# A change to a kernel

A Trainium2 kernel in Tile. Each change is traced through the code before it is run; then its result is given, and at the end why.

## The reference

~~~python
import numpy as np
def setup_inputs():
    B, S, N, D = (16, 4096, 2048, 512)
    return {'x': np.random.randn(B, S, D).astype(np.float32), 'indices': np.sort(np.stack([np.random.choice(S, N, replace=False) for _ in range(B)]), axis=1).astype(np.int64), 'w': np.random.randn(D, D).astype(np.float32)}
def reference(x, indices, w):
    B, S, D = x.shape
    N = indices.shape[1]
    b_idx = np.arange(B)[:, None]
    gathered = x[b_idx, indices, :].copy()
    cs = np.cumsum(gathered, axis=1)
    return np.matmul(cs, w).astype(np.float32)
import numpy as _np_drawn
_drawn = setup_inputs
def setup_inputs():
    _np_drawn.random.seed(137565180)
    return _drawn()
~~~

## The kernel

This version passes the check below.

~~~python
from contextlib import ExitStack
import concourse.bass as bass
import concourse.tile as tile
from concourse import bass_utils, mybir
from concourse.masks import make_identity
from concourse._compat import with_exitstack
P = 128
FP32 = mybir.dt.float32
FP16 = mybir.dt.float16
U32 = mybir.dt.uint32
@with_exitstack
def kernel_body(
    ctx: ExitStack,
    tc: tile.TileContext,
    x: bass.AP,
    indices: bass.AP,
    w: bass.AP,
    out: bass.AP,
):
    nc = tc.nc
    B, S, D = x.shape
    N = indices.shape[1]
    R = 2
    Q = P // R
    DC = D // P
    NT = N // P
    T = B * NT
    FIRST = 2
    AHEAD = 44
    assert D == 512 and N % (R * P) == 0 and T % P == 0
    x_flat = x.rearrange("b s d -> (b s) d")
    const = ctx.enter_context(tc.tile_pool(name="const", bufs=1))
    gp = ctx.enter_context(tc.tile_pool(name="gp", bufs=AHEAD + 4))
    csp = ctx.enter_context(tc.tile_pool(name="csp", bufs=5))
    outp = ctx.enter_context(tc.tile_pool(name="outp", bufs=10))
    psA = ctx.enter_context(tc.tile_pool(name="psA", bufs=3, space=bass.MemoryType.PSUM))
    psB = ctx.enter_context(tc.tile_pool(name="psB", bufs=5, space=bass.MemoryType.PSUM))
    ctx.enter_context(tc.manual_schedule())
    idx_first = const.tile([P, FIRST, 2], U32)
    with nc.allow_non_contiguous_dma(reason="a few indices, one per partition"):
        nc.sync.dma_start(
            out=idx_first[:],
            in_=indices[0, 0 : FIRST * P].bitcast(U32).rearrange("(t p w) -> p t w", p=P, w=2),
        )
    KI = T // P
    idx_rows = indices.bitcast(U32).rearrange("b (t q) -> (b t) q", q=2 * P)
    idx64 = const.tile([P, KI, 2 * P], U32)
    for k in range(KI):
        nc.sync.dma_start(out=idx64[:, k, :], in_=idx_rows[k * P : (k + 1) * P, :])
    w32 = const.tile([P, DC, D], FP32)
    nc.sync.dma_start(out=w32[:], in_=w.rearrange("(c p) d -> p c d", p=P))
    ut = const.tile([P, R, Q], FP16)
    nc.gpsimd.memset(ut[:], 1.0)
    nc.gpsimd.affine_select(
        out=ut[:],
        in_=ut[:],
        compare_op=mybir.AluOpType.is_ge,
        fill=0.0,
        base=0,
        pattern=[[1, R], [R, Q]],
        channel_multiplier=-1,
    )
    ident = const.tile([P, P], FP32)
    make_identity(nc, ident[:])
    idxf = const.tile([P, KI, P], FP32)
    idxg = const.tile([P, KI, P], U32)
    w16 = const.tile([P, DC, D], FP16)
    g16s, cst, obs = {}, {}, {}
    def gather(t):
        g16s[t] = gp.tile([P, D], FP16, name="g16")
        ap = idx_first[:, t, 0:1] if t < FIRST else idxg[:, t // P, t % P : t % P + 1]
        nc.gpsimd.indirect_dma_start(
            out=g16s[t][:],
            out_offset=None,
            in_=x_flat,
            in_offset=bass.IndirectOffsetOnAxis(ap=ap, axis=0),
            element_offset=(t // NT) * S * D,
        )
    def cumsum_tile(t):
        g, r = divmod(t, R)
        if r == 0:
            cst[g] = csp.tile([P, DC, R, P], FP16, name="csT")
        csT = cst[g]
        g16 = g16s.pop(t)
        pa = psA.tile([P, DC, R, Q], FP32, name="pa")
        for c in range(DC):
            nc.tensor.matmul(
                out=pa[:, c],
                lhsT=g16[:, c * P : (c + 1) * P],
                rhs=ut[:],
                start=(c == 0),
                stop=(c == DC - 1),
            )
        dst = csT[:, :, :, r * Q : (r + 1) * Q]
        if t % NT == 0:
            nc.vector.tensor_copy(out=dst, in_=pa[:])
            return
        if r == 0:
            last = cst[g - 1][:, :, R - 1, P - 1 : P]
        else:
            last = csT[:, :, R - 1, r * Q - 1 : r * Q]
        nc.vector.tensor_tensor(
            out=dst,
            in0=pa[:],
            in1=last.unsqueeze(2).broadcast_to([P, DC, R, Q]),
            op=mybir.AluOpType.add,
        )
    def project_tile(t):
        g, r = divmod(t, R)
        if r == 0:
            obs[g] = outp.tile([P, R, D], FP32, name="ob")
        csT = cst[g]
        pb = psB.tile([P, D], FP32, name="pb")
        for c in range(DC):
            nc.tensor.matmul(
                out=pb[:],
                lhsT=csT[:, c, r, :],
                rhs=w16[:, c, :],
                start=(c == 0),
                stop=(c == DC - 1),
            )
        nc.scalar.copy(out=obs[g][:, r, :], in_=pb[:])
        if r == R - 1:
            b, h = divmod(g, NT // R)
            dst = out[b, h * R * P : (h + 1) * R * P, :].rearrange("(p j) d -> p j d", j=R)
            nc.sync.dma_start(out=dst, in_=obs.pop(g)[:])
    for t in range(FIRST):
        gather(t)
    for k in range(KI):
        nc.vector.tensor_copy(out=idxf[:, k, :], in_=idx64[:, k, 0::2])
        idx_ps = psB.tile([P, P], FP32, name="idx_ps", tag="pb")
        nc.tensor.transpose(out=idx_ps[:], in_=idxf[:, k, :], identity=ident[:])
        nc.vector.tensor_copy(out=idxg[:, k, :], in_=idx_ps[:])
    for t in range(FIRST, AHEAD):
        gather(t)
    nc.scalar.copy(out=w16[:], in_=w32[:])
    LAG = R
    for t in range(T + LAG):
        if t + AHEAD < T:
            gather(t + AHEAD)
        if t < T:
            cumsum_tile(t)
        if t >= LAG:
            project_tile(t - LAG)
_INS = ['x', 'indices', 'w']
_OUTS = [((16, 2048, 512), 'float32')]
def kernel(**inputs):
    import numpy as _np
    import concourse.bacc as _bacc
    import concourse.tile as _tile
    from concourse import mybir as _mybir
    from concourse.bass_utils import run_bass_kernel_spmd as _run
    nc = _bacc.Bacc("TRN2", target_bir_lowering=False, num_devices=1)
    arrays, args = {}, []
    for name in _INS:
        a = _np.ascontiguousarray(inputs[name])
        if a.dtype.kind in "iu":
            a = a.astype(_np.int64)
        arrays[f"in_{name}_dram"] = a
        args.append(nc.dram_tensor(f"in_{name}_dram", a.shape, _mybir.dt.from_np(a.dtype), kind="ExternalInput").ap())
    for i, (shape, dtype) in enumerate(_OUTS):
        dt = _mybir.dt.from_np(_np.dtype(dtype))
        args.append(nc.dram_tensor(f"out_{i}_dram", shape, dt, kind="ExternalOutput").ap())
    with _tile.TileContext(nc) as tc:
        kernel_body(tc, *args)
    r = _run(nc, [arrays], core_ids=[0])
    got = tuple(r.results[0][f"out_{i}_dram"] for i in range(len(_OUTS)))
    return got[0]
~~~

## The check

Each version is built for the chip and then run in the instruction-level simulator with its race detector on. The run must end, and the outputs must be finite and agree with the reference within bounds. A version can fail by a data race, a semaphore race, a deadlock, NaN or inf, wrong values, a read of memory that it has not written, or a refusal by the build. The simulator fills memory that was never written with NaN and refuses most reads of bytes that still belong to an earlier tile. Tile gives a tile its slot at its first write; tiles of one tag take their slots in the order in which the code first writes them, while other ready work may be reordered; a deadlock over slots is found when the kernel is built.

## Change 1, to the kernel above

~~~diff
--- before.py
+++ after.py
@@ -2,12 +2,19 @@
 import concourse.bass as bass
 import concourse.tile as tile
 from concourse import bass_utils, mybir
-from concourse.masks import make_identity
 from concourse._compat import with_exitstack
 P = 128
 FP32 = mybir.dt.float32
 FP16 = mybir.dt.float16
 U32 = mybir.dt.uint32
+class Lane:
+    def __init__(self, eng):
+        self.eng = eng
+        self.seen = {}
+    def need(self, sem, value):
+        if value > 0 and self.seen.get(sem.num, 0) < value:
+            self.eng.wait_ge(sem, value)
+            self.seen[sem.num] = value
 @with_exitstack
 def kernel_body(
     ctx: ExitStack,
@@ -25,32 +32,153 @@
     DC = D // P
     NT = N // P
     T = B * NT
-    FIRST = 2
-    AHEAD = 44
+    G = T // R
+    GB = NT // R
+    KI = T // P
+    FIRST = R
+    NG = 16
+    NH = 3
+    NA = 4
+    NB = 2
+    NC = 4
+    NO = 8
+    AH = 2
     assert D == 512 and N % (R * P) == 0 and T % P == 0
     x_flat = x.rearrange("b s d -> (b s) d")
     const = ctx.enter_context(tc.tile_pool(name="const", bufs=1))
-    gp = ctx.enter_context(tc.tile_pool(name="gp", bufs=AHEAD + 4))
-    csp = ctx.enter_context(tc.tile_pool(name="csp", bufs=5))
-    outp = ctx.enter_context(tc.tile_pool(name="outp", bufs=10))
-    psA = ctx.enter_context(tc.tile_pool(name="psA", bufs=3, space=bass.MemoryType.PSUM))
-    psB = ctx.enter_context(tc.tile_pool(name="psB", bufs=5, space=bass.MemoryType.PSUM))
-    ctx.enter_context(tc.manual_schedule())
+    ps = ctx.enter_context(tc.tile_pool(name="ps", bufs=1, space=bass.MemoryType.PSUM))
     idx_first = const.tile([P, FIRST, 2], U32)
+    idx64 = const.tile([P, KI, 2 * P], U32)
+    idxf = const.tile([P, KI, P], FP32)
+    idxg = const.tile([P, KI, P], U32)
+    w32 = const.tile([P, DC, D], FP32)
+    w16 = const.tile([P, DC, D], FP16)
+    ut = const.tile([P, R, Q], FP16)
+    ident = const.tile([P, P], FP32)
+    g32 = [const.tile([P, R, D], FP32, name=f"g32_{i}") for i in range(NG // R)]
+    g16 = [const.tile([P, R, D], FP16, name=f"g16_{i}") for i in range(NH)]
+    cst = [const.tile([P, DC, R, P], FP16, name=f"cst{i}") for i in range(NC)]
+    ob = [const.tile([P, R, D], FP32, name=f"ob{i}") for i in range(NO)]
+    pa = [ps.tile([P, DC, R, Q], FP32, name=f"pa{i}") for i in range(NA)]
+    pb = [ps.tile([P, R, D], FP32, name=f"pb{i}") for i in range(NB)]
+    ctx.enter_context(tc.tile_critical(no_gpsimd_drain=False))
+    def sem(name):
+        return tc.alloc_semaphore(name)
+    s_first, s_w, s_ut, s_wc, s_if, s_pt, s_prep = (
+        sem(f"s_{n}") for n in ("first", "w", "ut", "wc", "if", "pt", "prep")
+    )
+    s_idx = [sem(f"s_idx{k}") for k in range(KI)]
+    s_g = [sem(f"s_g{i}") for i in range(NG)]
+    s_o = [sem(f"s_o{i}") for i in range(NO)]
+    s_c = sem("s_c")
+    s_a = sem("s_a")
+    s_d = sem("s_d")
+    s_b = sem("s_b")
+    s_e = sem("s_e")
+    pool, pe, dve, act, sp = (
+        Lane(e) for e in (nc.gpsimd, nc.tensor, nc.vector, nc.scalar, nc.sync)
+    )
+    def gather(t):
+        g, r = divmod(t, R)
+        pool.need(s_c, g + 1 - NG // R)
+        if t < FIRST:
+            pool.need(s_first, 16)
+            ap = idx_first[:, t, 0:1]
+        else:
+            pool.need(s_prep, t // P + 1)
+            ap = idxg[:, t // P, t % P : t % P + 1]
+        nc.gpsimd.indirect_dma_start(
+            out=g32[g % (NG // R)][:, r, :],
+            out_offset=None,
+            in_=x_flat,
+            in_offset=bass.IndirectOffsetOnAxis(ap=ap, axis=0),
+            element_offset=(t // NT) * S * D,
+        ).then_inc(s_g[t % NG], 16)
+    def cast(g):
+        for t in range(R * g, R * g + R):
+            act.need(s_g[t % NG], 16 * (t // NG + 1))
+        act.need(s_a, R * (g - NH + 1))
+        nc.scalar.copy(out=g16[g % NH][:], in_=g32[g % (NG // R)][:]).then_inc(s_c, 1)
+    def sums(t):
+        g, r = divmod(t, R)
+        pe.need(s_c, g + 1)
+        pe.need(s_ut, 4)
+        pe.need(s_d, t - NA + 1)
+        for c in range(DC):
+            mm = nc.tensor.matmul(
+                out=pa[t % NA][:, c],
+                lhsT=g16[g % NH][:, r, c * P : (c + 1) * P],
+                rhs=ut[:],
+                start=(c == 0),
+                stop=(c == DC - 1),
+            )
+        mm.then_inc(s_a, 1)
+    def carry(t):
+        g, r = divmod(t, R)
+        dve.need(s_b, R * (g - NC + 1))
+        dve.need(s_a, t + 1)
+        dst = cst[g % NC][:, :, :, r * Q : (r + 1) * Q]
+        if t % NT == 0:
+            nc.vector.tensor_copy(out=dst, in_=pa[t % NA][:]).then_inc(s_d, 1)
+            return
+        e = (r - 1) % R
+        last = cst[(t - 1) // R % NC][:, :, R - 1, e * Q + Q - 1 : e * Q + Q]
+        dve.need(s_d, t)
+        nc.vector.tensor_tensor(
+            out=dst,
+            in0=pa[t % NA][:],
+            in1=last.unsqueeze(2).broadcast_to([P, DC, R, Q]),
+            op=mybir.AluOpType.add,
+        ).then_inc(s_d, 1)
+    def project(g, j):
+        pe.need(s_wc, 1)
+        pe.need(s_d, R * (g + 1))
+        pe.need(s_e, g - NB + 1)
+        for c in range(DC):
+            mm = nc.tensor.matmul(
+                out=pb[g % NB][:, j],
+                lhsT=cst[g % NC][:, c, j, :],
+                rhs=w16[:, c, :],
+                start=(c == 0),
+                stop=(c == DC - 1),
+            )
+        mm.then_inc(s_b, 1)
+    def drain(g):
+        act.need(s_o[g % NO], 16 * (g // NO))
+        act.need(s_b, R * (g + 1))
+        nc.scalar.copy(out=ob[g % NO][:], in_=pb[g % NB][:]).then_inc(s_e, 1)
+    def store(g):
+        b, h = divmod(g, GB)
+        dst = out[b, h * R * P : (h + 1) * R * P, :].rearrange("(p j) d -> p j d", j=R)
+        sp.need(s_e, g + 1)
+        nc.sync.dma_start(out=dst, in_=ob[g % NO][:]).then_inc(s_o[g % NO], 16)
     with nc.allow_non_contiguous_dma(reason="a few indices, one per partition"):
         nc.sync.dma_start(
             out=idx_first[:],
             in_=indices[0, 0 : FIRST * P].bitcast(U32).rearrange("(t p w) -> p t w", p=P, w=2),
-        )
-    KI = T // P
+        ).then_inc(s_first, 16)
     idx_rows = indices.bitcast(U32).rearrange("b (t q) -> (b t) q", q=2 * P)
-    idx64 = const.tile([P, KI, 2 * P], U32)
-    for k in range(KI):
-        nc.sync.dma_start(out=idx64[:, k, :], in_=idx_rows[k * P : (k + 1) * P, :])
-    w32 = const.tile([P, DC, D], FP32)
-    nc.sync.dma_start(out=w32[:], in_=w.rearrange("(c p) d -> p c d", p=P))
-    ut = const.tile([P, R, Q], FP16)
-    nc.gpsimd.memset(ut[:], 1.0)
+    for k in range(KI):
+        nc.sync.dma_start(
+            out=idx64[:, k, :], in_=idx_rows[k * P : (k + 1) * P, :]
+        ).then_inc(s_idx[k], 16)
+    nc.sync.dma_start(out=w32[:], in_=w.rearrange("(c p) d -> p c d", p=P)).then_inc(s_w, 16)
+    for g in range(G):
+        store(g)
+    for g in range(G - NO, G):
+        sp.need(s_o[g % NO], 16 * (g // NO + 1))
+    nc.gpsimd.memset(ident[:], 1.0).then_inc(s_ut, 1)
+    nc.gpsimd.memset(ut[:], 1.0).then_inc(s_ut, 1)
+    pool.need(s_ut, 2)
+    nc.gpsimd.affine_select(
+        out=ident[:],
+        in_=ident[:],
+        compare_op=mybir.AluOpType.is_equal,
+        fill=0.0,
+        base=0,
+        pattern=[[-1, P]],
+        channel_multiplier=1,
+    ).then_inc(s_ut, 1)
     nc.gpsimd.affine_select(
         out=ut[:],
         in_=ut[:],
@@ -59,89 +187,41 @@
         base=0,
         pattern=[[1, R], [R, Q]],
         channel_multiplier=-1,
-    )
-    ident = const.tile([P, P], FP32)
-    make_identity(nc, ident[:])
-    idxf = const.tile([P, KI, P], FP32)
-    idxg = const.tile([P, KI, P], U32)
-    w16 = const.tile([P, DC, D], FP16)
-    g16s, cst, obs = {}, {}, {}
-    def gather(t):
-        g16s[t] = gp.tile([P, D], FP16, name="g16")
-        ap = idx_first[:, t, 0:1] if t < FIRST else idxg[:, t // P, t % P : t % P + 1]
-        nc.gpsimd.indirect_dma_start(
-            out=g16s[t][:],
-            out_offset=None,
-            in_=x_flat,
-            in_offset=bass.IndirectOffsetOnAxis(ap=ap, axis=0),
-            element_offset=(t // NT) * S * D,
-        )
-    def cumsum_tile(t):
-        g, r = divmod(t, R)
-        if r == 0:
-            cst[g] = csp.tile([P, DC, R, P], FP16, name="csT")
-        csT = cst[g]
-        g16 = g16s.pop(t)
-        pa = psA.tile([P, DC, R, Q], FP32, name="pa")
-        for c in range(DC):
-            nc.tensor.matmul(
-                out=pa[:, c],
-                lhsT=g16[:, c * P : (c + 1) * P],
-                rhs=ut[:],
-                start=(c == 0),
-                stop=(c == DC - 1),
-            )
-        dst = csT[:, :, :, r * Q : (r + 1) * Q]
-        if t % NT == 0:
-            nc.vector.tensor_copy(out=dst, in_=pa[:])
-            return
-        if r == 0:
-            last = cst[g - 1][:, :, R - 1, P - 1 : P]
-        else:
-            last = csT[:, :, R - 1, r * Q - 1 : r * Q]
-        nc.vector.tensor_tensor(
-            out=dst,
-            in0=pa[:],
-            in1=last.unsqueeze(2).broadcast_to([P, DC, R, Q]),
-            op=mybir.AluOpType.add,
-        )
-    def project_tile(t):
-        g, r = divmod(t, R)
-        if r == 0:
-            obs[g] = outp.tile([P, R, D], FP32, name="ob")
-        csT = cst[g]
-        pb = psB.tile([P, D], FP32, name="pb")
-        for c in range(DC):
-            nc.tensor.matmul(
-                out=pb[:],
-                lhsT=csT[:, c, r, :],
-                rhs=w16[:, c, :],
-                start=(c == 0),
-                stop=(c == DC - 1),
-            )
-        nc.scalar.copy(out=obs[g][:, r, :], in_=pb[:])
-        if r == R - 1:
-            b, h = divmod(g, NT // R)
-            dst = out[b, h * R * P : (h + 1) * R * P, :].rearrange("(p j) d -> p j d", j=R)
-            nc.sync.dma_start(out=dst, in_=obs.pop(g)[:])
-    for t in range(FIRST):
+    ).then_inc(s_ut, 1)
+    for t in range(T):
         gather(t)
     for k in range(KI):
-        nc.vector.tensor_copy(out=idxf[:, k, :], in_=idx64[:, k, 0::2])
-        idx_ps = psB.tile([P, P], FP32, name="idx_ps", tag="pb")
-        nc.tensor.transpose(out=idx_ps[:], in_=idxf[:, k, :], identity=ident[:])
-        nc.vector.tensor_copy(out=idxg[:, k, :], in_=idx_ps[:])
-    for t in range(FIRST, AHEAD):
-        gather(t)
-    nc.scalar.copy(out=w16[:], in_=w32[:])
-    LAG = R
-    for t in range(T + LAG):
-        if t + AHEAD < T:
-            gather(t + AHEAD)
-        if t < T:
-            cumsum_tile(t)
-        if t >= LAG:
-            project_tile(t - LAG)
+        dve.need(s_idx[k], 16)
+        nc.vector.tensor_copy(out=idxf[:, k, :], in_=idx64[:, k, 0::2]).then_inc(s_if, 1)
+    for k in range(KI):
+        pe.need(s_ut, 3)
+        pe.need(s_if, k + 1)
+        nc.tensor.transpose(
+            out=pb[k % NB][:, 0, :P], in_=idxf[:, k, :], identity=ident[:]
+        ).then_inc(s_pt, 1)
+    for k in range(KI):
+        dve.need(s_pt, k + 1)
+        nc.vector.tensor_copy(out=idxg[:, k, :], in_=pb[k % NB][:, 0, :P]).then_inc(s_prep, 1)
+    for t in range(T):
+        carry(t)
+    for t in range(R * AH):
+        sums(t)
+    pe.need(s_prep, KI)
+    for g in range(G):
+        for j in range(R):
+            t = R * (g + AH) + j
+            if t < T:
+                sums(t)
+            project(g, j)
+    cast(0)
+    act.need(s_w, 16)
+    nc.scalar.copy(out=w16[:], in_=w32[:]).then_inc(s_wc, 1)
+    for g in range(1, AH + 1):
+        cast(g)
+    for g in range(G):
+        if g + AH + 1 < G:
+            cast(g + AH + 1)
+        drain(g)
 _INS = ['x', 'indices', 'w']
 _OUTS = [((16, 2048, 512), 'float32')]
 def kernel(**inputs):
~~~

### Trace

1. The diff, hunk by hunk.
- Hunk 1: drops `make_identity`; adds `Lane.need`, which emits `wait_ge` unless the value is 0 or less or already awaited.
- Hunk 2: T=256, G=128, GB=8, KI=2. The pools become fixed rings: `g32` 8 (fp32), `g16` 3, `cst` 4, `ob` 8, `pa` 4, `pb` 2. All work sits in `tile_critical` with hand semaphores. The SP stream holds loads, stores and final waits. Pool builds `ident` and `ut`, counted on `s_ut`.
- Hunk 3: streams for Pool (gathers), DVE (index copies, `carry`), PE (transposes, `sums`, `project`) and ACT (`cast`, `w16`, `drain`). The transposes now land in `pb`.

2. Space. PSUM: `pa` is 4·2·64·4 = 2 KiB, four banks; `pb` is 2·512·4 = 4 KiB, two tiles, four banks. That is 8 of 8 banks. SBUF per partition: `g32` 32, `g16` 6, `cst` 8, `ob` 32, constants about 17, roughly 95 KiB. Semaphores: 7+2+16+8+5 = 38. Everything fits.

3. Operands. The gather is fp32 to fp32; the cast moved to ACT. Each `pb[..][:, j]` is 512 fp32, one bank. `drain` reads both banks of a tile in one instruction, which the Trainium skill (Advanced Engine Details and Errata) allows on trn2. `carry` has one PSUM input. The transpose writes fp32 from fp32.

4. `ident`, `ut` and `s_ut`. Both memsets increment, and `pool.need(s_ut, 2)` holds the selects until both finish. The `ident` predicate is p − i == 0, which keeps 1.0 on the diagonal. Then two increments follow on the same semaphore: the `ident` select, and directly behind it the `ut` select, with no wait between.
`sums` waits `pe.need(s_ut, 4)`, the full count, so `ut` is covered.
The transposes wait `pe.need(s_ut, 3)`. Question: can the third increment be the one from the `ut` select? Both come from the Pool queue. The Trainium skill (GPSIMD Engine Reference) states that each core takes the next instruction after finishing its share of the current one, and that an instruction completes only when all eight cores are done. Every core does its `ident` share before its `ut` share, so the join for `ut` cannot precede the last core's `ident` share. That points to 3 meaning `ident`. The same page ties write completion to the data having landed, and does not state outright that two completions are signalled in issue order. The suspicion is small but not fully closed.

5. Index preparation. `idx_first`, each `idx64[:, k]` and `w32` have their own semaphore, awaited at 16. `idxf[:, k]` is released by `s_if` k+1. Transpose 0 writes bank 0 of `pb[0]`, transpose 1 bank 0 of `pb[1]`, so the DVE read of the first can overlap the second without sharing a bank. `project(0, 0)` overwrites `pb[0][:, 0]` only after `pe.need(s_prep, KI)` = 2. `gather(2)` waits `s_prep` ≥ 1, `gather(128)` waits ≥ 2, before reading `idxg`.

6. Gather ring. Tile t writes `g32[g % 8][:, r]` and increments `s_g[t % 16]`; (g%8)·2 + r = t%16, so each slot has one semaphore.
- t=0..15: `s_c` need ≤ 0, no wait.
- t=16: g=8, `s_c` ≥ 1, `cast(0)` has read `g32[0]`.
- t=255: g=127, `s_c` ≥ 120, `cast(119)`, slot 7.
`cast(8)` waits `s_g[0]`, `s_g[1]` ≥ 32; `cast(127)` waits ≥ 256. Could a later gather fill an earlier count? `gather(t+16)` issues only after `cast` of t's group, which ran after the wait for t's 16. One DMA per semaphore is in flight.

7. `g16`. `cast(3)` waits `s_a` ≥ 2, so `sums(0)`, `sums(1)` have read `g16[0]`. `cast(127)` waits ≥ 250, tiles 248 and 249 of group 124, slot 1. `sums` waits `s_c` ≥ g+1. The increment sits on the last matmul, and matmuls complete in program order.

8. `pa`. `sums(4)` waits `s_d` ≥ 1, `carry(0)` done with `pa[0]`; `sums(255)` waits ≥ 252, `carry(251)`, slot 3. `carry(t)` waits `s_a` ≥ t+1. `start=(c == 0)` clears the bank's bits, and c=1..3 overwrite their own columns.

9. `cst` and `last`. For t=1: e=0, `cst[0]`, column 63. For t=2: e=1, `cst[0]`, column 127, the previous group. Both match the old indices, and `dve.need(s_d, t)` orders the read after `carry(t-1)`.
Overwrite: `carry(8)` waits `s_b` ≥ 2, both projects of group 0. The other reader of `cst[0]` is `carry(2)`. For non-boundary t, the `s_d` ≥ t wait covers it. At t=16 the early return skips that wait; `cst[0]` then holds group 4, read by `carry(10)`. `carry(15)` waited `s_d` ≥ 15 earlier on the same engine, which includes `carry(10)`.
`project(g, j)` waits `s_d` ≥ 2g+2 and `s_wc` ≥ 1.

10. `pb`, `ob`, stores. `project(2, 0)` waits `s_e` ≥ 1, `drain(0)`. `drain(g)` waits `s_b` ≥ 2g+2, so PE has left both banks. `drain(8)` waits `s_o[0]` ≥ 16; `drain(127)` waits `s_o[7]` ≥ 240, store 119. `store(g)` waits `s_e` ≥ g+1, and `store(g+8)` follows `drain(g+8)`, which followed store g's full count. The final waits reach 256 on all eight. `divmod(g, GB)` equals the old destination.

11. Deadlock. PE: transposes, `sums(0..3)`, `sums(4)`, `project(0,0)`, `sums(5)`, `project(0,1)`, `sums(6)`. ACT: `cast(0)`, `w16`, `cast(1)`, `cast(2)`, `cast(3)`, `drain(0)`, `cast(4)`.
In general `sums(2g+4)` needs `cast(g+2)`, which on ACT stands after `drain(g-2)`; that drain needs projects of g−2, already issued. `cast(g+2)` needs `s_a` ≥ 2g, earlier sums. `drain(g)` stands behind `cast(g+3)`, needing `s_a` ≥ 2g+2 and gathers needing `cast(g-5)`. `project(g)` needs `drain(g-2)` and `carry(2g+1)`, which needs `sums(2g+1)` and projects of g−4. Every wait points backwards. At the start, `gather(2)` blocks Pool on `s_prep`, but both selects precede it, so the transposes run. SP issues all loads before its first store wait.

12. Removed blocks. The automatic waits went with the pools: each read-after-write and overwrite has a hand wait in steps 4 to 10. On ACT, neighbours `cast` and `drain` share no bytes. On DVE, the `idxg` copies and `carry(0)` touch different banks.

13. Weighing. No fault is certain on any schedule, the values follow the old arithmetic with fp16 rounding moved from DMA to ACT, and no cycle appears. The riskiest new access is the transpose's read of `ident`, closed by `pe.need(s_ut, 3)` given each core's in-order work; if the two select increments count as unordered, a semaphore race is the likeliest failure. The forecast is a pass.

Verdict before the run: it passes the check (chance of passing: 66 in 100).

### Result

The version passed the check. It also gave the right result on a Trainium2 chip.

## Why change 1 passed

A near version failed with a data race:

~~~text
RaceCondition: Single-core race (core 0)
READ(ident_68) without proper synchronization with prior op WRITE(ident_68) which is Pool instruction #5, but this READ is only synchronized with Pool instructions through #4.
Prior Instruction I-368 :  PL Memset out=[dt.float32@ident_68_set:[[128, 128], [1, 128]]] mode=Const constant=1065353216 
Current Instruction I-369 :  PL TensorScalarAffineSelect out=[dt.float32@ident_68_set:[[128, 128], [1, 128]]] in=[R[Pool_zero], dt.float32@ident_68_set:[[128, 128], [1, 128]]] base=0 pattern=[[-1, 128]] channel_multiplier=1 compare_op=AluOpType.is_equal fill_value=nan  update:S[s_ut]++1
~~~

From that version to this one:

~~~diff
--- before.py
+++ after.py
@@ -103,5 +103,5 @@
         g, r = divmod(t, R)
         pe.need(s_c, g + 1)
-        pe.need(s_ut, 2)
+        pe.need(s_ut, 4)
         pe.need(s_d, t - NA + 1)
         for c in range(DC):
@@ -168,5 +168,7 @@
     for g in range(G - NO, G):
         sp.need(s_o[g % NO], 16 * (g // NO + 1))
-    nc.gpsimd.memset(ident[:], 1.0)
+    nc.gpsimd.memset(ident[:], 1.0).then_inc(s_ut, 1)
+    nc.gpsimd.memset(ut[:], 1.0).then_inc(s_ut, 1)
+    pool.need(s_ut, 2)
     nc.gpsimd.affine_select(
         out=ident[:],
@@ -178,5 +180,4 @@
         channel_multiplier=1,
     ).then_inc(s_ut, 1)
-    nc.gpsimd.memset(ut[:], 1.0)
     nc.gpsimd.affine_select(
         out=ut[:],
@@ -194,5 +195,5 @@
         nc.vector.tensor_copy(out=idxf[:, k, :], in_=idx64[:, k, 0::2]).then_inc(s_if, 1)
     for k in range(KI):
-        pe.need(s_ut, 1)
+        pe.need(s_ut, 3)
         pe.need(s_if, k + 1)
         nc.tensor.transpose(
~~~

The exposed place is the setup on the Pool queue. Inside `tile_critical`, each `affine_select` reads in place the tile that a `memset` just wrote. The original kernel had the same pair on `ut`, where Tile's own semaphores ordered it.

Here both memsets carry `.then_inc(s_ut, 1)`, and `pool.need(s_ut, 2)` stands before the first select. Only the two memsets can raise `s_ut` to 2, because both later increments sit behind that wait.

The near version issued `nc.gpsimd.memset(ident[:], 1.0)` with no increment and no wait. The message names that pair: memset I-368 writes `ident_68`, and select I-369 reads it while synchronized only through Pool instruction #4, the write being #5. The memset of `ut` stood unguarded in the same way and would likely be reported next (not run).

The rule comes from the message: queue order on Pool does not order a read after a write. The Trainium skill (GPSIMD Engine Reference) states the hazard for partitions written by a different core. Here each core rereads its own partitions. The near version on a chip: not run.

The rings hold by code: `pool.need(s_c, g + 1 - NG // R)` keeps one DMA in flight per `s_g` semaphore.

The trace in hindsight. Step 4 named the deciding line, `pool.need(s_ut, 2)`, but step 13 ranked the transposes' read of `ident` as the riskiest access. That doubt is settled for the check: no semaphore race was reported. The chip run gave the right result, which does not prove the completion order of the two selects.

Step 9 is false at "The other reader of `cst[0]` is `carry(2)`": `carry(1)` also reads it, at column 63. At t=16 the write covers columns 0 to 63, so the overlapping reader is `carry(9)`; `carry(10)` reads column 127. The wait `s_d` ≥ 15 covers both.

Step 4's predicate "p − i == 0" rested on a guess at how `affine_select` evaluates its pattern.

To carry over. When Tile code moves into `tile_critical` with hand semaphores, check each same-engine pair where one instruction reads what the previous one wrote, such as a Pool `memset` followed by an in-place `affine_select`, for an increment on the writer and a wait before the reader. Then recount every other wait on that semaphore.
